# A change to a kernel

A Trainium2 kernel in raw Bass. Each change is traced through the code before it is run; then its result is given, and at the end why.

## The inputs

From the reference program:

~~~python
D_MODEL = 1024
BATCH = 1
SEQ = 256
DEPTH = 1
HEAD_DIM = 64
MIX_WIDTH = D_MODEL
ATTN_HEADS = 6
ATTN_KV_HEADS = 2
ATTN_GROUP = ATTN_HEADS // ATTN_KV_HEADS
ATTN_WIDTH = ATTN_HEADS * HEAD_DIM
ATTN_KV_WIDTH = ATTN_KV_HEADS * HEAD_DIM
WINDOW = 128
BLOCK_Q = 128
N_BUCKETS = 32
MAX_EXACT = N_BUCKETS // 2
MAX_DISTANCE = WINDOW
RWKV_HEADS = 6
RWKV_HEAD_DIM = 64
RWKV_WIDTH = RWKV_HEADS * RWKV_HEAD_DIM
D_DECAY_LORA = 32
D_AAA_LORA = 32
D_MV_LORA = 16
D_GATE_LORA = 64
RWKV_SHIFT_COLS = 3 * RWKV_WIDTH + D_DECAY_LORA + D_AAA_LORA + D_GATE_LORA
MEM_TOKENS = 256
MEM_HEADS = 4
MEM_WIDTH = MIX_WIDTH - ATTN_WIDTH - RWKV_WIDTH
IN_BASE = ATTN_WIDTH + 2 * ATTN_KV_WIDTH + RWKV_SHIFT_COLS + MEM_WIDTH
D_FF = 2816
CONV_WIDTH = 3
EPS = 1e-6
GN_EPS = 64e-5
L2_EPS = 1e-12
MOBA_HEADS = 8
MOBA_HEAD_DIM = 64
MOBA_BLOCK = 256
MOBA_TOPK = 3
MOBA_Q_CHUNK = 64
DIFF_HEADS = 4
DIFF_HEAD_DIM = 64
ATTN_Q_BLOCK = 128
ROPE_THETA = 10000.0
N_GROUPS = 4
EXPERT_TOPK = 2
def setup_inputs(seed=0):
    out = dict(first_inputs(seed))
    for name, value in second_inputs(seed + 1).items():
        if name != "x":
            out[name + "_2"] = value
    return out
def setup_inputs(seed=0):
    import zlib
    import numpy as np
    out = dict(_drawn_inputs(seed))
    spreads = {}
    factors = {'attn_q_norm': 3.748,
     'attn_k_norm': 3.945,
     'attn_sinks': 8.0,
     'rwkv_w2': 2.744,
     'rwkv_k_k': 3.917,
     'rwkv_ln_b': 7.286,
     'mem_norm_g': 5.857,
     'mem_q_norm': 8.0,
     'mem_k_norm': 8.0,
     'conv_b': 3.394,
     'b_ada_2': 3.362,
     'norm1_g_2': 8.0,
     'lambda_q1_2': 8.0,
     'lambda_k1_2': 8.0,
     'lambda_q2_2': 3.106,
     'lambda_k2_2': 7.409,
     'diff_subln_g_2': 8.0,
     'norm2_g_2': 7.447,
     'b_group_2': 8.0,
     'b_expert_2': 22.271,
     'final_g_2': 8.266}
    for name, (base, spread) in spreads.items():
        noise = np.random.default_rng([zlib.crc32(name.encode()), seed]).standard_normal(out[name].shape)
        drawn = base * np.exp(spread * noise) if base else spread * noise
        out[name] = jnp.asarray(drawn.astype(out[name].dtype))
    for name, factor in factors.items():
        out[name] = (out[name] * factor).astype(out[name].dtype)
    return out
~~~

## The kernel

This version passes the check below. Parts that the changes do not touch are left out, as marked.

~~~python
import math
import numpy as np
import concourse.bass as bass
from concourse import mybir
T = 256
D = 1024
NEG = -1.0e30
LAM0 = 0.8 - 0.6 * math.exp(-0.3 * 0)
NSLOT = 32
NE = 32
def const_layout():
    names = [("ident", 128), ("ones", 128), ("cos", 256), ("sin", 256),
# ... lines 13 to 15 left out
    at, off = {}, 0
    for n, w in names:
        at[n] = (off, w)
        off += w
    return at, off
def const_table():
    at, width = const_layout()
# ... lines 23 to 98 left out
    def wait_ge(self, sem, value):
        if self.seen.get(id(sem), 0) < value:
            self.eng.wait_ge(sem, value)
            self.seen[id(sem)] = value
def block_kernel(nc, A, out):
# ... lines 104 to 111 left out
    CL, CW = const_layout()
    CA, CT = CL["bo"][0], CL["turn"][0]
    BASE = 16512
    ctx = ExitStack()
    with ctx:
        s = {n: ctx.enter_context(nc.semaphore("s_" + n)) for n in SEMS}
        def sb(name, off, n, dt=F):
            if off + n > 53208:
                raise ValueError(name)
            return nc.alloc_sbuf_tensor_at(name, [128, n], dt, offset=BASE + 4 * off)[:, :]
        def v(ap, n):
            return ap.rearrange("p (n t) -> p n t", n=n)
# ... lines 124 to 126 left out
        psum = [psum_all[:, 512 * i:512 * i + 512] for i in range(8)]
# ... lines 128 to 130 left out
        cst = sb("cst", 24576, CA)
# ... lines 132 to 199 left out
        acc = [sb(f"acc{i}", o, 512) for i, o in enumerate((43568, 52400, 44080, 47264, 47776, 48288))]
# ... lines 201 to 220 left out
        rs3 = sb("rs3", 42144, 512)
        odr = [sb(f"odr{z}", 40096 + 1024 * z, 1024, R) for z in range(2)]
        more = [sb("w6", 36000, 4096), sb("w7", 48816, 4096), sb("w8", P1, 4096), sb("w9", 27808, 4096)]
        o_ = CL["OHB"][0]
        sgl = [cst[0:64, o_ + 256 * i:o_ + 256 * i + 256] for i in range(2)]
        hh = [cst[64:128, o_ + 256 * i:o_ + 256 * i + 256] for i in range(2)]
        gq2 = cst[:, CL["cos"][0]:CL["cos"][0] + 256]
        gt = sb("gt", 40096, 512)
# ... lines 229 to 235 stand in the diff
        tb = cst[:, o_ + 512:o_ + 648]
        turned_gs = [cst[:, o_ + 656 + 128 * i:o_ + 784 + 128 * i] for i in range(2)]
        nat, sumc, c36 = (cst[:, o_ + o:o_ + o + n] for o, n in ((912, 16), (928, 36), (964, 36)))
        shw = sb("shw", 42144, 288)
        ht3 = sb("ht3", 44704, 2048)
        ost = [sb(f"ost{i}", 44008 + 1024 * i, 1024) for i in range(2)]
        RT = sb("rout", 44008, 640)
        PwT = [sb(f"pwt{i}", 46128 + 256 * i, 256) for i in range(2)]
        xg = [sb(f"xg{i}", 46768 + 1024 * i, 1024) for i in range(2)]
        C = {n: cst[:, o:o + w] for n, (o, w) in CL.items() if o < CA}
        C.update({n: cst2[:, o - CA:o - CA + w] for n, (o, w) in CL.items() if CA <= o < CT})
# ... lines 247 to 264 left out
        for name, cnt in PARAMS:
            if not name:
                continue
            r0 = gpos[name]
            if name in ("attn_q_norm", "attn_k_norm", "mem_q_norm", "mem_k_norm"):
                for h in range(2):
                    plist.append((rows[r0 % 128:r0 % 128 + 1, 128 * (r0 // 128) + 64 * h:128 * (r0 // 128) + 64 * h + 64], A[name]))
                continue
            flat = A[name]
            if name == "conv_w":
                flat = flat.rearrange("a i (t p) -> (a i t) p", p=128)
            elif name == "rwkv_r_k":
# ... lines 277 to 295 left out
        def wcols(ap, c0, n, at=0):
# ... lines 297 to 300 left out
        w_in2, w_o2 = A["w_in_2"][0, :, :], A["w_out_2"][0, :, :]
        class Chunk:
            def __init__(self, name, parts, slot_no, before, tok):
                self.name, self.parts, self.slot_no, self.before, self.tok = name, parts, slot_no, before, tok
                self.ap = SLOTS[slot_no]
        SLOTS = slot + more
        chunks, held, counts = {}, {}, [0] * 10
        def place(name, slot_no, *parts):
            counts[slot_no] += 16 * len(parts)
            chunks[name] = Chunk(name, parts, slot_no, held.get(slot_no), (s[f"ring{slot_no}"], counts[slot_no]))
            held[slot_no] = name
# ... lines 312 to 317 left out
        for slot_no, (name, part) in [(0, (("in", 0), wcols(w_in[512:1024, :], 1664, 512, 2048))), (1, (("in", 1), wcols(w_in, 1024, 512))),
# ... lines 319 to 322 left out
            place(name, slot_no, part)
        ADA_ROWS = ((0, 3), (3, 6), (6, 8))
        def ada_rows(i, a, b):
            return lambda sl: v(sl[:, 0:512 * (b - a)], b - a), w_ada[128 * a:128 * b, 512 * i:512 * i + 512].rearrange("(k p) n -> p k n", p=128)
        ORD2 = (2, 0, 1, 3, 4, 5, 6, 7, 8, 9)
        late = [*[(("up", i), (wcols(w_up, 256 * i, 256), wcols(w_up, 2816 + 256 * i, 256, 2048))) for i in range(11)],
                *[(("down", i), (wcols(w_dn[512 * i:min(512 * i + 512, 2816), :], 0, 1024),)) for i in range(6)],
                *[(("in2", i), (wcols(w_in2, 512 * c, 512),)) for i, c in enumerate(ORD2)],
                (("pm", 0), (wcols(A["w_proj_moba_2"][0, :, :], 0, 1024),)), (("pd", 0), (wcols(A["w_proj_diff_2"][0, :, :], 0, 1024),)),
                *[(("out2", i), (wcols(w_o2, 512 * i, 512),)) for i in range(2)]]
        for i, (name, parts) in enumerate(late):
            if i == 11:
                for n in range(8, 12):
                    chunks["ada", n] = Chunk(("ada", n), [ada_rows(n, a, b) for a, b in ADA_ROWS], 1, held[1], (s["ada_w"], 48 * (n - 7)))
                    held[1] = ("ada", n)
            place(name, (2, 0, 1)[i % 3] if i < 11 else 1 if name == ("out2", 1) else 2 * (i % 2), *parts)
        EXS = (6, 8, 0, 7, 2, 1, 4, 5, 3, 9)
        def expert_parts(e):
            return [(lambda sl: v(sl, 8), A["w_gate_2"][0, e, :, :].rearrange("(p k) n -> p k n", p=128)),
# ... lines 342 to 367 stand in the diff
            w = chunks["down", c].ap[:, 0:1024 * k].rearrange("p (k n) -> p k n", k=k)
            halves += [(("down", c), w[:, :, 512 * z:512 * z + 512]) for z in range(2)] if c < 5 else [(("down", c), w)]
        for name, k in [(("in2", i), 8) for i in range(10)] + [(("pm", 0), 4), (("pd", 0), 4)] + [(("out2", i), 8) for i in range(2)]:
            n = 4096 // k
            halves += [(name, chunks[name].ap.rearrange("p (k n) -> p k n", k=k)[:, :, n // 2 * z:n // 2 * z + n // 2]) for z in range(2)]
        HALF0 = {"up": 0, "down": 22, "in2": 33, "pm": 53, "pd": 55, "out2": 57}
        def half_w(j):
            k = halves[j][1].shape[1]
            n = halves[j][1].shape[2]
            return [sp_r[j % 3][z][:, 0:k * n].rearrange("p (k n) -> p k n", k=k) for z in range(2)]
        def used(name):
            if name[0] in HALF0:
                return s["split"], 2 * (HALF0[name[0]] + 2 * name[1] + (1 if name == ("down", 5) else 2))
            if name[0] == "in":
                return {0: (s["qp"], 1), 1: (s["rp"], 3), 2: (s["qp"], 2), 3: (s["qp"], 4), 4: (s["rp"], 5)}[name[1]]
            if name[0] == "kv":
                return s["qp"], 6
            if name[0] == "ada":
                return ada_done(name[1]) if name[1] < 11 else (s["ada_sum"], 9)
            if name[0] == "out":
                return s["wo_mm"], 3 + name[1]
            if name == ("ex", 0, 0):
                return s["first"], 1
            return (s["m_dn"], name[1] + 1) if name[2] >= 2 else (s["m_gu"], name[1] + 1)
# ... lines 392 to 397 left out
        def mm(q, o, l, r, start=True, stop=True):
            return q.eng.matmul(o, l, r, start=start, stop=stop, skip_group_check=True)
        def pace(q, b, n, cols=256):
            for _ in range(n):
                mm(q, psum[b][:, 0:cols], ident, cst[:, 0:cols])
# ... lines 403 to 406 left out
        PAR = [(0, 0, 16), (0, 16, n_first), (1, 0, 128), (2, 0, n_par - 256)]
        def par_pe(q, i, b):
            r, _, n = PAR[i]
# ... lines 410 to 416 left out
        def norms_sc(q, n, src, rdy, junk):
            e = q.eng
            q.wait_ge(*rdy)
            for h in range(2):
                q.wait_ge(s["nsc"], 4 * n + h)
                e.activation(junk, src[:, h, :], ACT.Square, accum_out=nss[:, 2 * n + h:2 * n + h + 1]).then_inc(s["nsc"], 1)
        def roots_sc(q, n):
            e = q.eng
            for h in range(2):
                q.wait_ge(s["nve"], 6 * n + 2 * h + 2)
                e.activation(nss[:, 2 * n + h:2 * n + h + 1], nrr[:, 2 * n + h:2 * n + h + 1], ACT.Sqrt).then_inc(s["nsc"], 1)
        def norms_ve(q, n):
            e = q.eng
            for h in range(2):
                b = nrr[:, 2 * n + h:2 * n + h + 1]
                q.wait_ge(s["nsc"], 4 * n + h + 1)
# ... lines 433 to 435 left out
        def scaled_ve(q, n, src, dst):
            e = q.eng
            for h in range(2):
                q.wait_ge(s["nsc"], 4 * n + h + 3)
# ... lines 440 to 442 left out
        def norm_sc(q, n, src, rdy, junk, hs=(0, 1)):
            e = q.eng
            for h in hs:
                for w in rdy[h]:
                    q.wait_ge(*w)
                q.wait_ge(s["nsc"], 4 * n + 2 * h)
                e.activation(junk, src[:, h, :], ACT.Square, accum_out=nss[:, 2 * n + h:2 * n + h + 1]).then_inc(s["nsc"], 1)
                q.wait_ge(s["nve"], nve_of(n, h) + 2)
                e.activation(nss[:, 2 * n + h:2 * n + h + 1], nrr[:, 2 * n + h:2 * n + h + 1], ACT.Sqrt).then_inc(s["nsc"], 1)
        part_ss = sml(144, 4)
        def later_squares_sc(q, n, src, rdy, junk):
            q.wait_ge(s["nsc"], 4 * n + 2)
# ... lines 455 to 457 left out
            t.then_inc(s["nsc"], 1)
        def later_root_sc(q, n):
            q.wait_ge(s["nve"], nve_of(n, 1) + 2)
            q.eng.activation(nss[:, 2 * n + 1:2 * n + 2], nrr[:, 2 * n + 1:2 * n + 2], ACT.Sqrt, scale=1024.0).then_inc(s["nsc"], 1)
        def later_norm_ve(q, n, src, dst):
            e = q.eng
            a, b = nss[:, 2 * n + 1:2 * n + 2], nrr[:, 2 * n + 1:2 * n + 2]
            q.wait_ge(s["nsc"], 4 * n + 3)
# ... lines 466 to 468 left out
            q.wait_ge(s["nsc"], 4 * n + 4)
            for z in range(2):
                sl = slice(512 * z, 512 * z + 512)
                e.tensor_scalar(v(dst, 2)[:, 1, sl], src[:, 1, sl], a, None, MUL).then_inc(s["nve"], 1)
        def by_k(a):
            return a.rearrange("p (n k) -> p k n", k=8)
        def norm_ve(q, n, src, dst, after=(), hs=(0, 1), order=None):
# ... lines 476 to 478 left out
            for h in hs:
                a, b = nss[:, 2 * n + h:2 * n + h + 1], nrr[:, 2 * n + h:2 * n + h + 1]
                q.wait_ge(s["nsc"], 4 * n + 2 * h + 1)
# ... lines 482 to 484 left out
                q.wait_ge(s["nsc"], 4 * n + 2 * h + 2)
# ... lines 486 to 490 left out
        def feat_pe(q, n, src, freed, hs=(0, 1)):
# ... lines 492 to 503 left out
        def feat_ve(q, n, dst, gcol, sem, parts=None, hs=(0, 1)):
            e = q.eng
            for h in hs:
# ... lines 507 to 511 left out
                if parts is not None:
                    for k in range(0, 8, 4):
                        hi, lo = (v(p, 8)[:, k:k + 4, 128 * h:128 * h + 128] for p in parts)
                        q.wait_ge(s["nhi"], FIRST_PARTS + 4 * (n - 2) + 2 * h + k // 4 + 1)
                        e.tensor_tensor(lo, v(dst, 8)[:, k:k + 4, 128 * h:128 * h + 128], hi.bitcast(F), SUB).then_inc(s["nlo"], 1)
        def hi_sc(q, n, src, parts, sem, per, hs=(0, 1)):
            for h in hs:
                for k in range(0, 8, 4):
                    i = 2 * h + k // 4
                    sl = (slice(None), slice(k, k + 4), slice(128 * h, 128 * h + 128))
                    q.wait_ge(s[sem], per * (i + 1))
                    q.eng.activation(v(parts[0], 8)[sl], v(src, 8)[sl], ACT.Copy).then_inc(s["nhi"], 1)
# ... lines 524 to 533 left out
        W_HI = {9: 0, 4: 1, 5: 3, 6: 2, ("q", 0): 1, ("q", 1): 5, 0: 4, 1: 0}
# ... lines 535 to 540 left out
        def whole(ch, c0, r=False):
            return (slotr if r else slot)[ch.slot_no].rearrange("p (k n) -> p k n", k=8)[:, :, c0:c0 + 128]
        def w_hi_sc(q, w):
            ch, c0 = w_of(w)
            q.wait_ge(*ch.tok)
            if w in (9, ("q", 0), ("q", 1)):
                q.wait_ge(s["in_a"], 16)
# ... lines 548 to 551 left out
            if w == 0:
                q.wait_ge(s["nsc"], 6)
# ... lines 554 to 568 left out
        def split_pe(q, o, w, ks):
            ch, c0 = w_of(w)
            q.wait_ge(s["nlo"], HI_AT[w])
            hi, lo = v(w_hi[W_HI[w]], 8), whole(ch, c0, True)
# ... lines 573 to 575 left out
        def rpair_steps(q, n):
            b = n % 3
            take(q, b)
            for h, tile in enumerate(PAIRS[n]):
                c, c0 = R_AT[tile]
                ch = chunks["in", c]
                q.wait_ge(*ch.tok)
# ... lines 583 to 589 left out
        def first_pair_pe(q):
            take(q, 0)
            w = cols8(chunks["in", 0], 512)
            for z in range(2):
                q.wait_ge(*((s["in_a"], 16), chunks["in", 0].tok)[z])
# ... lines 595 to 620 left out
        QPAIRS = [(0, 1, ("in", 0), 256, 3), (2, 3, ("in", 3), 0, 1), (4, 5, ("in", 3), 256, 2), (6, 7, ("kv", 0), 0, 0)]
# ... lines 622 to 624 left out
        def qpair_pe(q, n):
            i, _, name, c0, b = QPAIRS[n]
            q.wait_ge(*chunks[name].tok)
# ... lines 628 to 639 left out
        def qpair_sc(q, n):
            i, _, _, _, b = QPAIRS[n]
# ... lines 642 to 739 left out
        def hsum_ve(q, n, b, dst, scale, eps, floor=None):
# ... lines 741 to 792 left out
        def ada_gp(q):
            e, w = q.eng, v(chunks["ada", 0].ap, 8)
            q.wait_ge(*chunks["ada", 0].tok)
# ... lines 796 to 810 left out
        def ada_ve(q, i):
            e, w = q.eng, v(chunks["ada", i].ap, 8)
            q.wait_ge(*chunks["ada", i].tok)
# ... lines 814 to 835 left out
        def ada_late_gp(q, n):
# ... lines 837 to 839 left out
            q.wait_ge(*(used(ch.before) if n == 0 else (s["ada_d"], 8 * i - 8 + ADA_ROWS[z][0])))
            q.eng.dma_start(dst(ch.ap), src).then_inc(ch.tok[0], 16)
        def ada_late_ve(q):
            for i in range(8, 12):
                ch, o = chunks["ada", i], lacc_of(i) if i > 9 else spare
                for z, (a, b) in enumerate(ADA_ROWS):
                    w = ch.parts[z][0](ch.ap)
                    q.wait_ge(ch.tok[0], ch.tok[1] - 16 * (2 - z))
# ... lines 848 to 1066 left out
        def lora_sc(q, z):
            p0, k_, dst, bn = LORA[z]
            for i in range(3):
                q.wait_ge(s["r_mm"], RN["lo", z, i])
# ... lines 1071 to 1219 left out
        def rwkv_pe(q):
# ... lines 1221 to 1259 left out
            for z, i in PAIRS64:
                sl = slot_of(0, z, i)
# ... lines 1262 to 1266 left out
            for lv in range(1, 6):
                for a in range(2):
# ... lines 1269 to 1272 left out
                    for g in range(2):
                        for i in range(3):
                            for half, k in ((LO, 2 * a + g), (HI, 2 * a + 1 - g))[::-1 if g else 1]:
                                sl = 3 * k + i
# ... lines 1277 to 1280 left out
                for a in range(2):
                    take(q, 4 + 2 * a)
                    take(q, 5 + 2 * a)
                    for g in range(2):
                        for i in range(3):
                            for y in range(2):
                                for half, k in ((LO, 2 * a + g), (HI, 2 * a + 1 - g))[::-1 if g else 1]:
                                    sl = 3 * k + i
# ... lines 1289 to 1295 left out
            for c in range(2):
# ... lines 1297 to 1300 left out
                for z, i in PAIRS64:
                    sl = slot_of(c, z, i)
# ... lines 1303 to 1320 left out
            def y_values(c, b):
                for n, (z, i) in enumerate(PAIRS64):
                    sl = slot_of(c, z, i)
                    o = 128 * i + 64 * z
                    mm(q, b[:, o:o + 64], MK[:, 256 * sl + 128:256 * sl + 256], VTv[:, c, i, 64 * z:64 * z + 64], n == 0, False)
            def y_sa(c, b):
                for z, i in PAIRS64:
                    sl = slot_of(c, z, i)
# ... lines 1329 to 1351 left out
            def rhs_values(z):
                for i in range(3):
                    sl = slot_of(1, z, i)
# ... lines 1355 to 1458 left out
        def rwkv_ve(q):
# ... lines 1460 to 1482 left out
            for c in range(2):
                for i in range(3):
                    for z in range(2):
                        sl = slot_of(c, z, i)
# ... lines 1487 to 1489 left out
                        e.copy_predicated(Mrb[:, 128 * sl:128 * sl + 128], i32(C["IU"]), b[:, 0:128]).then_inc(s["r_m"], 1)
                    yield
            for k in range(4):
                b = psum[4 + k][:, 0:384].rearrange("p (s z t) -> p s z t", s=3, z=2)
                sl = slice(3 * k, 3 * k + 3)
# ... lines 1495 to 1540 left out
        def wout_pe(q, h):
# ... lines 1542 to 1544 left out
            for c in range(2):
                w = v(chunks["out", c].ap, 8)
                q.wait_ge(*chunks["out", c].tok)
# ... lines 1548 to 1651 left out
        def split_sc(q, j, pieces=(0, 1)):
# ... lines 1653 to 1655 left out
            q.wait_ge(*chunks[name].tok)
            q.wait_ge(*(half_done(j - 3) if j > 2 else (s["npe"], 12) if j == 2 else (s["r_n"], 8)))
            for z in pieces:
                ks = ksplit(j)[z]
                q.eng.activation(half_w(j)[0][:, ks, :], src[:, ks, :], ACT.Copy).then_inc(s["hi"], 1)
        def split_ve(q, j, pieces=(0, 1)):
# ... lines 1662 to 1664 left out
            for z in pieces:
                ks = ksplit(j)[z]
                q.wait_ge(s["hi"], 2 * j + z + 1)
                q.eng.tensor_tensor(w[1][:, ks, :], src[:, ks, :], w[0][:, ks, :].bitcast(F), SUB).then_inc(s["split"], 1)
# ... lines 1669 to 1680 left out
        def fshift_ve(q, n, dst, gcol, shift, parts=None, hs=(0, 1), between=None):
            for h in hs:
                for z in range(2):
# ... lines 1684 to 1692 left out
                    if parts is not None:
                        hi, lo = (v(p, 8)[:, 4 * z:4 * z + 4, 128 * h:128 * h + 128] for p in parts)
                        q.wait_ge(s["nhi"], FIRST_PARTS + 4 * (n - 2) + i + 1)
                        q.eng.tensor_tensor(lo, v(dst, 8)[:, 4 * z:4 * z + 4, 128 * h:128 * h + 128], hi.bitcast(F), SUB).then_inc(s["nlo"], 1)
        def fshift_sc(q, n, dst, gcol, shift, parts=None, hs=(0, 1)):
            for h in hs:
                for z in range(2):
# ... lines 1700 to 1708 left out
                    if parts is not None:
                        q.wait_ge(s["fs_a" if z else "fs_v"], 2 * (n - 3) + h + 1)
                        q.eng.activation(v(parts[0], 8)[:, 4 * z:4 * z + 4, 128 * h:128 * h + 128], o, ACT.Copy).then_inc(s["nhi"], 1)
# ... lines 1712 to 1715 left out
        def up_pe(q):
            for j in range(22):
                q.wait_ge(s["split"], 2 * j + 2)
# ... lines 1719 to 1759 left out
        def down_pe(q, between):
# ... lines 1761 to 1768 left out
            for c in range(4):
                q.wait_ge(s["a_lo"], 2 * c + 2)
                for z in range(2):
                    q.wait_ge(s["split"], 2 * (22 + 2 * c + z) + 2)
# ... lines 1773 to 1775 left out
            for h in range(2):
                for z in range(2):
                    q.wait_ge(s["split"], 2 * (30 + z) + 2)
# ... lines 1779 to 1783 left out
                q.wait_ge(s["split"], 2 * 32 + 2)
# ... lines 1785 to 1853 left out
        def proj2_pe(q):
            for g in PIECES:
# ... lines 1856 to 1861 left out
                if h < 20:
                    j, b = 33 + h, psum[p_bank(h)]
                    if part < 2:
                        q.wait_ge(s["split"], 2 * j + 1 + part)
# ... lines 1866 to 1961 left out
        def proj2_ve(q, late_ada):
# ... lines 1963 to 1965 left out
            for g in PIECES:
# ... lines 1967 to 1977 left out
                if u is not None and UNITS2[u][0] == "moba":
                    kind, pr, blk, nk, w, P = unit2_of(u)
                    sl = (slice(None), pr, slice(128 * blk, 128 * blk + 128))
                    q.wait_ge(s["t_c"], u + 1)
                    e.tensor_tensor(omv[1][sl], psum[4][:, 0:128], omv[0][sl].bitcast(F), SUB).then_inc(s["t_l"], 1)
# ... lines 1983 to 2026 left out
        def merge_pe(q, z, src, ns=range(0, 8, 2)):
            for n in ns:
                j = 53 + 2 * z + n // 4
                q.wait_ge(s["split"], 2 * j + 2)
# ... lines 2031 to 2096 left out
        def out2_pe(q):
            for h in range(2):
                take(q, OB[h])
            for z in range(2):
                q.wait_ge(s["split"], 2 * (57 + z) + 2)
# ... lines 2102 to 2105 left out
            for h in range(2):
                free[OB[h]] = [(s["x_mix"], 2 * h + 1)]
                take(q, OB[2 + h])
                for z in range(2):
                    q.wait_ge(s["split"], 2 * (59 + z) + 2)
# ... lines 2111 to 2137 left out
                    e.tensor_tensor(o, o, gt[:, 0:w], ADD).then_inc(s["x_mix"], 1)
        w36v = v(w36, 8)
        rw = Count()
        def router_gp(q):
            e = q.eng
            q.wait_ge(s["od_sq"], 2)
            e.dma_start(w36v[:, :, 0:4], A["w_group_2"][0, :, :].rearrange("(k p) n -> p k n", p=128)).then_inc(s["rt"], 16)
            e.dma_start(w36v[:, :, 4:36], A["w_expert_2"][0, :, :].rearrange("(k p) n -> p k n", p=128)).then_inc(s["rt"], 16)
            e.dma_start(b36[0:1, 0:4], A["b_group_2"]).then_inc(s["rt"], 16)
# ... lines 2147 to 2153 stand in the diff
            o = ro[0]
            ro[0] += 2 * n
            return v(RT[:, o:o + 2 * n], 2)
        mxg, ohg, ktg, kmg, nmg, eeg, gw = rget(1), rget(4), rget(4), rget(1), rget(1), rget(4), rget(1)
        em, of = rget(32), rget(4)
        mx1, oh1, kt1, km1, nm1, ee1, zz1 = rget(1), rget(32), rget(32), rget(1), rget(1), rget(32), rget(1)
        mx2, oh2, kt2, km2, tot = rget(1), rget(32), rget(32), rget(1), rget(1)
        Aa, Ww, rk = (v(RK[:, 64 * i:64 * i + 64], 2) for i in range(3))
        em2 = rget(32)
        lgv = rget(36)
        lgp = v(psum[7][:, 64:136], 2)
        NAT, WGT, C36, HT67, LG = 2, 7, 8, 9, 11
        def nat_ve(q):
            q.wait_ge(s["rt"], 80)
            q.wait_ge(s["md"], 2)
            for z, src in enumerate((mods[:, 8:16], modc[:, 16:24])):
                q.eng.tensor_tensor(v(turned_gs[z], 16), v(tb[:, 0:128], 16), bc(src.unsqueeze(1), [128, 16, 8]), MUL).then_inc(s["rt_v"], rw.up())
        def nat_pe(q):
            q.wait_ge(s["rt_v"], NAT)
# ... lines 2173 to 2175 left out
            t.then_inc(s["rt_mm"], 1)
            free[6] = [(s["rt_v"], NAT + 1)]
        def weights36_ve(q):
            e, sv, tv = q.eng, s["rt_v"], v(shw, 8)
            q.wait_ge(s["rt_mm"], 1)
# ... lines 2181 to 2188 left out
        def c36_pe(q):
            q.wait_ge(s["rt_v"], WGT)
            mm(q, take(q, 7)[:, 0:36], ones, sumc).then_inc(s["rt_mm"], 1)
            free[7] = [(s["rt_v"], C36)]
        def c36_ve(q):
            q.wait_ge(s["rt_mm"], 2)
            q.eng.tensor_copy(c36, psum[7][:, 0:36]).then_inc(s["rt_v"], rw.up())
        PARTS = [(0, range(0, 4), 4, 2), (1, range(0, 4), 0, 4), (0, range(4, 8), 6, 6), (1, range(4, 6), 1, 8), (1, range(6, 8), 2, 10)]
        def part_of(n):
            h, ks, b, _ = PARTS[n]
# ... lines 2199 to 2212 left out
        def part_ve(q):
            dst, src = part_of(4)
            q.wait_ge(s["npe"], 21)
            q.eng.tensor_copy(dst, src).then_inc(s["rt_v"], rw.up())
        def logits_pe(q, h, ks):
            take(q, 7)
            for k in ks:
                q.wait_ge(*((s["rt_x"], (1, 3)[k // 4]) if h == 0 else (s["rt_x"], 2) if k < 4 else (s["rt_x"], 4) if k < 6 else (s["rt_v"], HT67)))
                t = mm(q, lgp[:, h, :], v(ht3, 8)[:, k, 128 * h:128 * h + 128], w36v[:, k, :], k == 0, k == 7)
            return t
        def rms_ve(q, h):
            e = q.eng
            a, b = nss[:, 8 + h:9 + h], nrr[:, 8 + h:9 + h]
            q.wait_ge(s["nsc"], 17 + 2 * h)
# ... lines 2227 to 2229 left out
        def x2_ve(q):
            q.wait_ge(s["nsc"], 18)
            q.eng.tensor_scalar(v(X2[:, 0:1024], 8), by_k(x[:, 0, :]), nss[:, 8:9], None, MUL).then_inc(s["nve"], 1)
        def x2_sc(q):
            q.wait_ge(s["nsc"], 20)
            q.wait_ge(s["o2_mm"], 5)
            q.eng.activation(v(X2[:, 1024:2048], 8), by_k(x[:, 1, :]), ACT.Copy, scale=nss[:, 9:10]).then_inc(s["nsc"], 1)
        def logits_ve(q):
            e = q.eng
            q.wait_ge(s["rt_mm"], 3)
            q.wait_ge(s["nsc"], 20)
            q.wait_ge(s["rt_v"], C36)
            for h in range(2):
                e.scalar_tensor_tensor(out=lgv[:, h, :], in0=lgp[:, h, :], scalar=nss[:, 8 + h:9 + h], in1=c36, op0=MUL, op1=ADD).then_inc(s["rt_v"], rw.up())
        def router_pe(q):
# ... lines 2245 to 2247 left out
            logits_pe(q, 1, range(4, 8)).then_inc(s["rt_mm"], 1)
# ... lines 2249 to 2252 left out
            t.then_inc(s["rt_mm"], 1)
# ... lines 2254 to 2257 left out
            mm(q, b[:, 32:64], ones, Aa[:, 0, :], False, True).then_inc(s["rt_mm"], 1)
            c = take(q, 6)
            mm(q, c[:, 0:32], ones, Aa[:, 0, :], True, False)
            mm(q, c[:, 0:32], ones, Aa[:, 1, :], False, True).then_inc(s["rt_mm"], 1)
# ... lines 2262 to 2276 left out
        def router_ve(q):
# ... lines 2278 to 2294 left out
            q.wait_ge(s["rt_mm"], 5)
# ... lines 2296 to 2299 left out
        def most_ve(q):
            q.wait_ge(s["rt_mm"], 6)
# ... lines 2302 to 2319 left out
        def router_sc(q):
            e = q.eng
            for n, (src, mx, nm, ee, zz) in enumerate(((lgv[:, :, 0:4], mxg, nmg, eeg, gw), (em, mx1, nm1, ee1, zz1))):
                q.wait_ge(s["rt_v"], LG + 7 + n)
# ... lines 2324 to 2328 left out
        xgv = [v(g, 8) for g in xg]
# ... lines 2330 to 2333 left out
        for e_ in range(NE):
            if e_ % 4 == 0:
                ORDER.append(("w", e_ // 4))
# ... lines 2337 to 2340 left out
        ROT = {k: 4 + n % 4 for n, k in enumerate(ORDER)}
        GK = (0, 4, 1, 5, 2, 6, 3, 7)
        def moe_sp(q, table):
            for e_ in range(NE):
                for z in range(3):
                    ch = table["ex", e_, z]
                    if ch.before is not None:
                        q.wait_ge(*ch.before)
                    for dst, src in ch.parts:
                        q.eng.dma_start(dst(ch.ap), src).then_inc(ch.tok[0], 16)
        def moe_pe(q, table, first):
            fr = {b: list(free[b]) if first else [] for b in range(8)}
# ... lines 2353 to 2356 left out
            def gather(n):
# ... lines 2358 to 2360 left out
                q.wait_ge(s["m_P"], m + 1)
                q.wait_ge(s["nsc"], 21)
# ... lines 2363 to 2365 left out
                fr[b] = [(s["m_xg_v" if n % 2 else "m_xg_a"], n // 2 + 1)]
            def weights(m):
                b = ROT["w", m]
                q.wait_ge(s["m_pw_v"], m + 1)
                bank(b)
                for i in range(2):
                    t = q.eng.transpose(psum[b][:, 128 * i:128 * i + 128], Pw[:, 128 * i:128 * i + 128], ident)
                t.then_inc(s["m_pw_t"], 1)
                fr[b] = [(s["m_pw"], m + 1)]
# ... lines 2375 to 2386 stand in the diff
                q.wait_ge(*cu.tok)
# ... lines 2388 to 2395 stand in the diff
                        down_products(0)
                t.then_inc(s["m_gu"], 1)
                fr[b] = [(s["m_hh"], e_ + 1)]
            def first_gate_up():
                for z in range(2):
                    ch, o = table["ex", 0, z], bank(4 + 2 * z)
                    q.wait_ge(*ch.tok)
                    for k in range(4):
                        q.wait_ge(s["m_xg_a"], k + 1)
                        q.wait_ge(s["m_xg_v"], k + 1)
                        for j in range(4):
                            kj = 4 * (j // 2) + k
                            w = v(ch.ap, 8)[:, kj, :].rearrange("p (n z c) -> p z n c", z=2, c=2)[:, j % 2, :, :]
                            t = mm(q, o[32 * j:32 * j + 32, 0:256], xgv[0][:, kj, 0:32], w, k == 0, k == 3)
                    t.then_inc(s["m_gu" if z else "first"], 1)
                fr[4] = fr[6] = [(s["m_hh"], 1)]
            def down_turn(e_):
                i = e_ % 2
                q.wait_ge(s["m_hh"], e_ + 1)
                bank(6)
                for c in range(2):
                    t = q.eng.transpose(psum[6][:, 64 * c:64 * c + 64], hh[i].rearrange("p (n c) -> p c n", c=2)[:, c, :], ident[64:128, 64:128])
                t.then_inc(s["m_tr"], 1)
                fr[6] = [(s["m_ht"], e_ + 1)]
            def down_products(e_):
# ... lines 2421 to 2428 stand in the diff
                    q.wait_ge(*cd[f * len(cd) // 4].tok)
                    o = 64 * (f % 2) + 32 * (f // 2)
                    for j in range(4):
                        t = mm(q, psum[7][32 * j:32 * j + 32, 0:256], hts[i][:, o:o + 32], wd[f][:, 256 * j:256 * j + 256], f == 0, f == 3)
                t.then_inc(s["m_dn"], 1)
                fr[7] = [(s["m_os"], 4 * e_ + 4 if e_ < NE - 2 else 4 * NE - 7)]
            def down(e_):
                down_turn(e_)
                down_products(e_)
            def gain():
                q.wait_ge(s["gb"], 96)
                for z in range(2):
                    o = bank(6 - z)
                    for n in range(4):
                        r = 4 * z + n
                        t = mm(q, o[:, 128 * n:128 * n + 128], bc(ident[0:8, r:r + 1], [8, 128]), gf8[0:8, :])
# ... lines 2445 to 2465 left out
            def combine4(i):
                q.wait_ge(s["m_pw"], 9)
                q.wait_ge(s["m_os"], 4 * NE - 7 + i)
# ... lines 2469 to 2505 left out
        def moe_sc(q, first):
            e = q.eng
            def gather(n):
# ... lines 2509 to 2512 left out
                if n >= 16:
                    q.wait_ge(s["m_gu"], 4 * (n // 8) - 4)
                e.activation(xgv[n // 8 % 2][:, k, :], psum[ROT["g", n]][:, 0:128], ACT.Identity, scale=mods[:, 8 + k:9 + k],
                             bias=modc[:, 16 + k:17 + k]).then_inc(s["m_xg_a"], 1)
            def gate_up(e_):
                i = e_ % 2
                q.wait_ge(s["m_gu"], e_ + 1)
                q.wait_ge(s["m_hh"], 1 if first and e_ == 1 else e_ - 1)
                e.activation(sgl[i], psum[4 + e_ % 2][0:64, 0:256], ACT.Silu).then_inc(s["m_sg"], 1)
            def first_gate_up():
# ... lines 2523 to 2526 left out
                q.wait_ge(s["m_gu"], 1)
# ... lines 2528 to 2538 left out
            for e_ in range(NE - 3):
# ... lines 2540 to 2549 left out
                if e_ == NE - 4:
                    q.wait_ge(s["m_pw_t"], 9)
                    q.wait_ge(s["m_gu"], 28)
# ... lines 2553 to 2556 left out
            if first:
                q.wait_ge(s["first"], 6)
                for z in range(2):
                    e.activation(gf[:, 512 * z:512 * z + 512], psum[6 - z], ACT.Copy).then_inc(s["first"], 1)
# ... lines 2561 to 2564 left out
            q.wait_ge(s["m_ht"], NE)
            e.activation(sml(116, 1), ones[:, 0:1], ACT.Sqrt)
        def moe_ve(q, first):
# ... lines 2568 to 2574 left out
            def places(m):
                q.wait_ge(s["m_pw_v"], m - 1)
                q.wait_ge(s["m_g_mm"], 8 * m - 8)
                e.tensor_tensor(Pv[m % 2], bc(rk[:, :, 4 * m:4 * m + 4].unsqueeze(3), [128, 2, 4, 32]),
                                bc(C["iota"].unsqueeze(1).unsqueeze(1), [128, 2, 4, 32]), EQ).then_inc(s["m_P"], 1)
            def weights(m):
                q.wait_ge(s["m_P"], m + 1)
# ... lines 2582 to 2587 left out
            def gather(n):
# ... lines 2589 to 2592 left out
                if n >= 16:
                    q.wait_ge(s["m_gu"], 4 * (n // 8) - 4)
                e.tensor_scalar(xgv[n // 8 % 2][:, k, :], psum[ROT["g", n]][:, 0:128], mods[:, 8 + k:9 + k], modc[:, 16 + k:17 + k], MUL, ADD).then_inc(s["m_xg_v"], 1)
# ... lines 2596 to 2602 left out
                e.tensor_tensor(sgl[0], psum[4][0:64, 0:256], sgl[0], ADD).then_inc(s["first"], 1)
                q.wait_ge(s["first"], 4)
                e.tensor_tensor(sgl[1], psum[6][0:64, 0:256], sgl[1], ADD).then_inc(s["first"], 1)
# ... lines 2606 to 2615 left out
            def output(e_):
                g, r = e_ // 4, 32 * (e_ % 4)
                q.wait_ge(s["m_dn"], e_ + 1)
                if e_ > NE - 3:
                    q.wait_ge(s["m_gu"], 28)
                    e.tensor_tensor(ost4[e_ - NE + 2], psum[7][:, 0:256], gq2, MUL).then_inc(s["m_os"], 1)
# ... lines 2622 to 2663 left out
        def rounds(q, body, me, last=None):
# ... lines 2665 to 2667 left out
            with eng.If(n > NSLOT):
# ... lines 2669 to 2683 left out
                if last is not None:
# ... lines 2685 to 2694 left out
        def final_ve(q, again_=0):
            e = q.eng
            for i in range(2):
# ... lines 2698 to 2704 left out
                e.scalar_tensor_tensor(out=x[:, i, :], in0=half_banks(i), scalar=fr_[:, i:i + 1], in1=gf, op0=MUL, op1=MUL).then_inc(s["f_v"], 1)
        block = ctx.enter_context(nc.Block())
        @block.sync
        def _(e):
            q = Queue(e)
            e.dma_start(x, A["x"].rearrange("a (b p) d -> p (a b) d", p=128)).then_inc(s["x_io"], 16)
            e.dma_start(ident, A["consts"][:, 0:128]).then_inc(s["cst"], 16)
            in_a, in_a_src = wcols(w_in[0:512, :], 1664, 512)
            e.dma_start(in_a(chunks["in", 0].ap), in_a_src).then_inc(s["in_a"], 16)
            for ch in chunks.values():
                if ch.name == ("in", 1):
                    for d, src in plist1[N_ACT:]:
                        e.dma_start(d, src).then_inc(s["par1"], 16)
                if ch.name == ("in", 2):
                    e.dma_start(v(Xm, 2), A["mem"].rearrange("a (b p) d -> p (a b) d", p=128)).then_inc(s["mem"], 16)
                    e.dma_start(cst[:, 128:CA], A["consts"][:, 128:CA]).then_inc(s["cst2"], 16)
                    e.dma_start(cst2, A["consts"][:, CA:CT]).then_inc(s["cst2"], 16)
# ... lines 2722 to 2745 stand in the diff
                elif ch.slot_no == 8:
                    q.wait_ge(*half_done(52))
                elif ch.slot_no == 9:
                    q.wait_ge(s["ada"], 6)
                    q.wait_ge(s["x_mix"], 10)
                    q.wait_ge(s["rt_mm"], 4)
                    q.wait_ge(s["nsc"], 21)
                elif ch.slot_no == 7:
                    q.wait_ge(s["mg_mm"], 4)
                    q.wait_ge(s["od_lo"], 4)
                if ch.slot_no == 6:
                    for w in ALL2 if ch.name[0] == "ex" else [(s["r_n"], 8), (s["a1_c"], NA)]:
                        q.wait_ge(*w)
                for dst, src in ch.parts:
                    e.dma_start(dst(ch.ap), src).then_inc(ch.tok[0], 16)
# ... lines 2761 to 2767 left out
        def _(e):
# ... lines 2769 to 2844 left out
        def _(e):
# ... lines 2846 to 2931 left out
        def _(e):
# ... lines 2933 to 2938 left out
            q.wait_ge(*chunks["in", 1].tok)
# ... lines 2940 to 2943 left out
            e.dma_start(gb[0], bc(A["b_ada_2"][:, 2048:3072], [128, 1024])).then_inc(s["gb"], 16)
            for j in range(4):
                e.dma_start(gq[32 * j:32 * j + 32, :], bc(A["b_ada_2"][:, 5120 + 256 * j:5376 + 256 * j], [32, 256])).then_inc(s["gb"], 16)
# ... lines 2947 to 2965 left out
        def _(e):
# ... lines 2967 to 2970 left out
            q.wait_ge(s["cst"], 16)
# ... lines 2972 to 2974 left out
            q.wait_ge(s["nsc"], 1)
            pace(q, 4, 3, 128)
            q.wait_ge(s["nsc"], 2)
# ... lines 2978 to 3055 left out
~~~

## The check

Each version is built for the chip and then run in the instruction-level simulator with its race detector on. The run must end, and the outputs must be finite and agree with the reference within bounds. A version can fail by a data race, a semaphore race, a deadlock, NaN or inf, wrong values, a read of memory that it has not written, or a refusal by the build. The simulator fills memory that was never written with NaN and refuses most reads of bytes that still belong to an earlier tile.

## Change 1, to the kernel above

~~~diff
--- before.py
+++ after.py
@@ -229,7 +229,7 @@
         hts = [sb(f"hts{i}", 40096 + 128 * i, 128) for i in range(2)]
         Pw = sb("pw", 40352, 256)
         junk3 = sb("junk3", 40608, 1024)
-        gf8, gf, gf_ = sb("gf8", 46640, 128), sb("gf", 27808, 1024), sb("wx", 40608, 1024)
+        gf8, gf = sb("gf8", 46640, 128), sb("gf", 40608, 1024)
         X2 = sb("x2", 41632, 2048)
         w36, b36 = (cst[:, CL["sin"][0] + o:CL["sin"][0] + o + n] for o, n in ((0, 288), (288, 40)))
         Pl = [sb("pl0", 43680, 256), sb("pl1", 52912, 256)]
@@ -342,26 +342,30 @@
                     (lambda sl: v(sl, 8), A["w_up_2"][0, e, :, :].rearrange("(p k) n -> p k n", p=128)),
                     (lambda sl: sl, A["w_down_2"][0, e, :, :].rearrange("(p c) n -> p (c n)", c=4))]
         order = [(e_, z) for e_ in range(NE - 2) for z in range(3)] + [(NE - 2, 0), (NE - 2, 1), (NE - 1, 0), (NE - 1, 1), (NE - 2, 2)]
-        extra = [gf_[:, 0:512], gf_[:, 512:1024], cst[:, CL["sin"][0]:CL["sin"][0] + 512], cst[:, o_ + 512:o_ + 1024]]
-        def three_up():
-            src = A["w_up_2"][0, 3, :, :].rearrange("(p k) n -> p (k n)", p=128)
-            place(("ex", 3, 1), EXS[0], (lambda sl: gf_, src[:, 0:1024]), (lambda sl: extra[2], src[:, 1024:1536]),
-                  (lambda sl: extra[3], src[:, 1536:2048]), (lambda sl: sl[:, 0:2048], src[:, 2048:4096]))
-        def three_down():
-            src = A["w_down_2"][0, 3, :, :].rearrange("(p c) n -> p (c n)", c=4)
-            place(("ex", 3, 2), EXS[1], (lambda sl: SLOTS[EXS[0]][:, 2048:4096], src[:, 0:2048]), (lambda sl: sl[:, 0:2048], src[:, 2048:4096]))
-            held[EXS[0]] = ("ex", 3, 2)
+        RUNS = [(40608, 1024), (45032, 1024), (24576 + o_ + 512, 512), (26880, 512), (24576 + CL["sin"][0], 640), (46384, 384)]
+        def run_parts():
+            src, at = A["w_up_2"][0, 3, :, :].rearrange("(p k) n -> p (k n)", p=128), 0
+            for i, (o, n) in enumerate(RUNS):
+                dst = sb(f"run{i}", o, n)
+                yield (lambda sl, dst=dst: dst), src[:, at:at + n]
+                at += n
+        def run_columns(a, b):
+            got, at = [], 0
+            for i, (o, n) in enumerate(RUNS):
+                lo, hi = max(a, at), min(b, at + n)
+                if lo < hi:
+                    got.append(sb(f"run{i}_{a}", o + lo - at, hi - lo))
+                at += n
+            return got
         for n, (e_, z) in enumerate(order):
             if (e_, z) == (3, 1):
-                three_up()
-            elif (e_, z) == (3, 2):
-                three_down()
+                chunks["ex", 3, 1] = Chunk(("ex", 3, 1), list(run_parts()), 0, None, (s["in_a"], 16 + 16 * len(RUNS)))
             else:
-                place(("ex", e_, z), EXS[n % 10], expert_parts(e_)[z])
+                place(("ex", e_, z), EXS[(n if n < 10 else n - 1) % 10], expert_parts(e_)[z])
         def last_rows(z):
             return (lambda sl: sl[:, 0:2048]), A["w_down_2"][0, NE - 1, 256 * z:256 * z + 256, :].rearrange("(p c) n -> p (c n)", c=2)
         for z in range(2):
-            place(("ex", NE - 1, 2 + z), EXS[(len(order) + z) % 10], last_rows(z))
+            place(("ex", NE - 1, 2 + z), EXS[(len(order) - 1 + z) % 10], last_rows(z))
         halves = [(("up", c), chunks["up", c].ap[:, 2048 * z:2048 * z + 2048].rearrange("p (k n) -> p k n", k=8)) for c in range(11) for z in range(2)]
         for c in range(6):
             k = 4 if c < 5 else 2
@@ -2147,7 +2151,7 @@
             e.dma_start(b36[0:1, 4:36], A["b_expert_2"]).then_inc(s["rt"], 16)
             q.wait_ge(s["od_mm"], 4)
             e.dma_start(tb, A["consts"][:, CT:CW]).then_inc(s["rt"], 16)
-            q.wait_ge(s["rt_mm"], 3)
+            q.wait_ge(s["m_gu"], 4)
             e.dma_start(gf8[0:8, :], A["final_g_2"].rearrange("(a d) -> a d", a=8)).then_inc(s["gb"], 16)
         ro = [0]
         def rget(n):
@@ -2375,12 +2379,14 @@
             def gate_up(e_):
                 b = 4 + e_ % 2
                 cg, cu = table["ex", e_, 0], table["ex", e_, 1]
-                wg, wu = ([w[:, k, :] for k in range(8)] for w in (v(cg.ap, 8), v(cu.ap, 8)))
+                wg, wu = ([[w[:, k, :]] for k in range(8)] for w in (v(cg.ap, 8), v(cu.ap, 8)))
                 if first and e_ == 3:
-                    wu = extra + wu[0:4]
+                    wu = [run_columns(512 * k, 512 * k + 512) for k in range(8)]
                 split = ("ex", e_, 3) in table
                 def columns(w, k, z):
-                    return w[k][:, 256 * z:256 * z + 256] if split else w[k].rearrange("p (n z c) -> p z n c", z=2, c=2)[:, z, :, :]
+                    if split:
+                        return [w[k][0][:, 256 * z:256 * z + 256]]
+                    return [a.rearrange("p (n z c) -> p z n c", z=2, c=2)[:, z, :, :] for a in w[k]]
                 q.wait_ge(s["m_xg_v"], 4 * (e_ // 4) + 4)
                 q.wait_ge(s["m_xg_a"], 4 * (e_ // 4) + 4)
                 q.wait_ge(*cg.tok)
@@ -2388,8 +2394,11 @@
                 bank(b)
                 for k in range(8):
                     for j in range(4):
-                        t = mm(q, psum[b][32 * j:32 * j + 32, 0:256], xgv[e_ // 4 % 2][:, k, 32 * (e_ % 4):32 * (e_ % 4) + 32],
-                               columns(wg if j < 2 else wu, k, j % 2), k == 0, k == 7)
+                        at = 0
+                        for w in columns(wg if j < 2 else wu, k, j % 2):
+                            n = 256 if split else 2 * w.shape[1]
+                            t = mm(q, psum[b][32 * j:32 * j + 32, at:at + n], xgv[e_ // 4 % 2][:, k, 32 * (e_ % 4):32 * (e_ % 4) + 32], w, k == 0, k == 7)
+                            at += n
                     if first and e_ == 1 and k == 3:
                         down_turn(0)
                     if first and e_ == 1 and k == 4:
@@ -2421,8 +2430,6 @@
                 i = e_ % 2
                 cd = [table["ex", e_, 2 + z] for z in range(2 if ("ex", e_, 3) in table else 1)]
                 wd = [v(d.ap, 4)[:, f, :] for d in cd for f in range(4 // len(cd))]
-                if first and e_ == 3:
-                    wd = [v(SLOTS[EXS[0]], 4)[:, 2, :], v(SLOTS[EXS[0]], 4)[:, 3, :], wd[0], wd[1]]
                 q.wait_ge(s["m_ht"], e_ + 1)
                 bank(7)
                 for f in range(4):
@@ -2722,24 +2729,10 @@
                 if ch.name in ADA_LATE:
                     continue
                 if ch.name == ("ex", 3, 1):
-                    q.wait_ge(*chunks["ex", 0, 0].tok)
-                    q.wait_ge(s["m_P"], 1)
-                    q.wait_ge(s["nsc"], 21)
-                    for dst, src in ch.parts[0:3]:
-                        e.dma_start(dst(ch.ap), src).then_inc(ch.tok[0], 16)
-                    q.wait_ge(*used(ch.before))
-                    dst, src = ch.parts[3]
-                    e.dma_start(dst(ch.ap), src).then_inc(ch.tok[0], 16)
-                    continue
-                if ch.name == ("ex", 3, 2):
-                    q.wait_ge(*chunks["ex", 0, 1].tok)
-                    dst, src = ch.parts[0]
-                    e.dma_start(dst(ch.ap), src).then_inc(ch.tok[0], 16)
-                    q.wait_ge(*used(ch.before))
-                    dst, src = ch.parts[1]
-                    e.dma_start(dst(ch.ap), src).then_inc(ch.tok[0], 16)
-                    continue
-                if ch.before is not None:
+                    q.wait_ge(s["nsc"], 20)
+                    q.wait_ge(s["rt_v"], LG)
+                    q.wait_ge(s["rt_mm"], 5)
+                elif ch.before is not None:
                     q.wait_ge(*used(ch.before))
                 elif ch.slot_no in (3, 4, 5):
                     q.wait_ge(s["o2_mm"], {4: 2, 5: 4, 3: 5}[ch.slot_no])
~~~

### Trace

1. Hunks in order.
 - (a) `gf` moves from word 27808 (inside slot 9) to 40608..41632. `gf_` goes.
 - (b) Expert 3's up weights go to six `RUNS` areas, with token `in_a` 112. `("ex",3,2)` becomes an ordinary chunk. The slot rotation is shifted by one after n = 10.
 - (c) The `gf8` load waits `m_gu` 4 instead of `rt_mm` 3.
 - (d) `gate_up` takes lists of column pieces per k.
 - (e) `down_products` loses its expert 3 case.
 - (f) The sync queue's two special branches become one set of waits: `nsc` 20, `rt_v` 11, `rt_mm` 5.

2. Run sizes and split. 1024+1024+512+512+640+384 = 4096, equal to the row of `(p k n)`. The boundaries are 0, 1024, 2048, 2560, 3072, 3712, 4096.
 For k=0, `run_columns(0,512)` gives one piece at 40608. For k=3 (1536..2048) it gives one piece at 45032+512. For k=6 (3072..3584) it gives one piece in run 4. For k=7 (3584..4096) it gives 128 columns of run 4 at offset 512, then 384 of run 5.
 Names such as `run4_3584` and `run5_3584` differ, and `first and e_ == 3` makes the calls once. The load writes the same bytes in the same order under `run{i}`.

3. Matmul pieces. `a.rearrange("p (n z c) -> p z n c", z=2, c=2)[:, z]` on 128 columns gives [128,32,2], so `n = 2 * w.shape[1]` = 64 and `at` runs 0..64. On 384 columns it gives 192, written to 64..256. An ordinary k gives n=128, hence 256 columns.
 In a split expert, `[w[k][0][:, 256*z:...]]` with n=256 keeps the old operand. Is accumulation damaged by two matmuls at k=7? Both have start False. The only start comes at k=0 over all 256 columns of that quadrant, so the has_written bits are set there; by the Trainium skill's PSUM page, later matmuls then add. Each j has its own 32-partition quadrant, and the two pieces use disjoint columns, so the sums are right.

4. Rotation. n=0..9 use `EXS[0..9]`. n=10 takes no place, n=11 takes `EXS[0]` = 6 with `before` `("ex",0,0)`, and n=12 takes slot 8 before (0,1). n=94 takes `EXS[93%10]` = `EXS[3]`. `len(order)` is 95, so the last rows take indices 94 and 95, mod 10 = 4 and 5. The sequence has no hole.
 `used(("ex",0,0))` is `first` 1, raised by `first_gate_up` at z=0. Then come `m_gu` 1 and `m_dn` 1. Does the sync queue block what the PE needs? Before the first such wait, experts 0 to 2 and (3,0), (3,1) have all been issued, so `first` 1 needs nothing later on that queue.
 Expert 3's down chunk is whole in slot 6, and `wd` from `v(d.ap,4)` now suits it.

5. The `("ex",3,1)` branch. Its `slot_no` is 0 and it is not in `held`, so no `before` can name it. After the three waits it skips the `elif` chain and the slot 6 test, and all six parts are issued by the common loop with +16 each: 16 + 96 = 112, as `tok` says.
 Could earlier waits on `in_a` 16 be met by the new increments? The printed ones stand early on the PE and Scalar queues. The new DMAs come after `rt_mm` 5 (a PE increment) and `nsc` 20 (a Scalar increment), both past those waits. All six completions share one total, and only that total is awaited, as the DMA page asks. The PE's `seen` is 16 at most, so the wait for 112 is emitted.

6. Former contents of runs 0 and 1.
 Run 0 (40608..41632) lies on `junk3` and on parts of `odr`. `junk3` appears to serve the squares. Norm 4 raises `nsc` to 17 and 19 for squares and to 18 and 20 for roots, so 20 covers the squares. `odr` belongs to the merge, before x is mixed and squared. `X2` starts at 41632, so `nsc` 21 is not needed for it.
 Run 1 (45032..46056) lies on `ht3` (44704..46752) and on `ost[1]`. The last printed `ht3` reader is `logits_pe(q, 1, range(4, 8))`, at `rt_mm` 3, below 5. RT sums to 574 words (44008..44582), clear of it. If `ost[1]` serves group 1, its first write follows `m_dn` 5, after expert 3's gate-up on the PE; the indexing line is left out.

7. Run 5 (46384..46768) covers `PwT[1]` (46384..46640), the tail of `ht3`, and `gf8` (46640..46768). Can `gf8` arrive before expert 3 reads? The new wait `m_gu` 4 answers: `first_gate_up` gives 1, and gate-ups 1, 2 and 3 give 2, 3 and 4, so the last read has completed.
 Can `PwT[1]` be filled early? It is the output of `weights(1)`, whose transposes come from the PE at bank `ROT["w",1]`; `ORDER` puts ("w",1) at expert 4. TensorE matmuls complete in program order, so a copy behind `m_pw_t` 2 follows gate-up 3. The PE loop itself is left out. `PwT[0]` (46128..46384) lies between runs 1 and 5.

8. The constant areas. Run 2 covers `tb`, `turned_gs`, `nat`, `sumc`, `c36`. The last printed read is `logits_ve`, whose two increments take `rt_v` from 9 to 11 = LG, so that wait closes run 2. Run 4 covers `w36` and `b36` (the sine columns 0..328) and goes on to 640. `w36` is closed by `rt_mm` 3 and so by 5.
 What lies in the sine area's 512..640 and in run 3 (26880..27392)? The layout is left out. `C["iota"]` is read by `places` for all groups, so an iota there would be destroyed. `rt_mm` 5 follows the hidden matmuls before `mm(q, b[:, 32:64], ones, ...)`, which would cover a ranking constant. This stays open, with no printed line showing a fault.

9. `gf` at 40608. It is written by Scalar after `first` 6, raised by `gain`, which waits `gb` 96: 16 + 64 + 16, the last from `gf8` after `m_gu` 4. So the write to `gf` follows expert 3's reads of run 0. Does a later square use `junk3` and spoil it? The final squares are left out; no printed line does so. Slot 9 may now be reloaded freely.

10. The GpSimd queue now stays at `m_gu` 4 before the `gf8` load. Would later work there be needed by experts 0 to 3? The printed `gq` and `gb` loads stand elsewhere on it, and only `gain` is shown waiting for `gf8`. The order after `router_gp` is left out, so a cycle is possible but not shown.

11. Weighing. Arithmetic, rotation, token and overlaps close on printed lines. What remains are the unseen constants under runs 3 and 4, the final junk buffer and the GpSimd tail. The riskiest new access is run 5 against `gf8`, closed by `q.wait_ge(s["m_gu"], 4)`. The forecast is a pass; the likeliest failure otherwise would be an overwritten constant or `gf`, seen as a race or as wrong values.

Verdict before the run: it passes the check (chance of passing: 75 in 100).

### Result

The version read memory that it had not written, or went out of bounds.

~~~text
RuntimeError: Attempt to read data for sbuf tensor run0_0_9354 (id: 167) accessed memory that's potentially conflicting with
  - run0_204 (line 121, 
~~~

## Trying a fix

The message refuses a read through tensor `run0_0_9354` (id 167), because its bytes conflict with `run0_204`; line 121 belongs to the latter and is the `return nc.alloc_sbuf_tensor_at(...)` of `sb`. The rest is cut. `run_parts` allocates `run0` at 40608 and the load writes through it. `run_columns(0, 512)` then allocates a second tensor, `run0_0`, at the same address, and expert 3's gate-up reads that one. Equal addresses do not make it the same tensor: the bytes still belong to `run0`. The change's `got.append(sb(...))` set this off; the removed `extra` took slices of the written `gf_`. Every run has the same slip. A repair must allocate each run once and hand slices of it to the matmuls; ordering waits cannot help.

~~~diff
--- before.py
+++ after.py
@@ -344,8 +344,9 @@
         order = [(e_, z) for e_ in range(NE - 2) for z in range(3)] + [(NE - 2, 0), (NE - 2, 1), (NE - 1, 0), (NE - 1, 1), (NE - 2, 2)]
         RUNS = [(40608, 1024), (45032, 1024), (24576 + o_ + 512, 512), (26880, 512), (24576 + CL["sin"][0], 640), (46384, 384)]
+        run_tiles = [sb(f"run{i}", o, n) for i, (o, n) in enumerate(RUNS)]
         def run_parts():
             src, at = A["w_up_2"][0, 3, :, :].rearrange("(p k) n -> p (k n)", p=128), 0
             for i, (o, n) in enumerate(RUNS):
-                dst = sb(f"run{i}", o, n)
+                dst = run_tiles[i]
                 yield (lambda sl, dst=dst: dst), src[:, at:at + n]
                 at += n
@@ -355,5 +356,5 @@
                 lo, hi = max(a, at), min(b, at + n)
                 if lo < hi:
-                    got.append(sb(f"run{i}_{a}", o + lo - at, hi - lo))
+                    got.append(run_tiles[i][:, lo - at:hi - at])
                 at += n
             return got
~~~

The load and all nine column pieces now go through the same six tensors, so the read meets bytes of its own tensor. Offsets are unchanged: k=7 still takes columns 512 to 640 of run 4 and all 384 of run 5. No space, count or wait changes. The remaining risk was hidden by the early stop: a constant still needed under runs 3 or 4, or a later use of `gf`'s area. A pass is likelier than not. Chance of passing: 80 in 100.

The patched version passed the check.

The run confirms that one tensor per run satisfies the check. It was not run on a chip, where equal addresses leave the program unchanged, so only the check is quieted. No overlap and no part of the change is given up. "must allocate each run once" is too strong: nine loads through the piece tensors, with the `in_a` total raised to 160, would also match reads to writes.

## Why change 1 failed

The check's text decides: most reads must go through the tensor that owns the bytes, this one included. Before the change, `extra` was sliced from `gf_` and `cst`, the objects that the load wrote through. The piece offsets, `o + lo - at`, already named the loaded addresses, and the PE waits for `in_a` 112, so by the code and the Trainium skill's DMA page a chip would read the right bytes; not run.

The trace in hindsight. Step 2 went wrong. It noted "Names such as `run4_3584` and `run5_3584` differ" and took distinct names as harmless, checking only for a name collision; then "The load writes the same bytes in the same order under `run{i}`" was allowed to settle the read, though the read goes under other names. The printed `sb` and the check's text on bytes of an earlier tile were enough to see it.

Step 11 named hidden constants, the final junk buffer and the GpSimd tail as the open risks; the patched version keeps the same areas and waits, so none of these fails this check. Its "overlaps close" judged addresses and time, never ownership; "on printed lines" was too much as well, since steps 6 and 7 rest in part on lines left out and step 8 left two areas open. It also named run 5 against `gf8` as the riskiest new access, but the access that failed was the read of run 0 through its second tensor. The 4096 total, slot indices 94 and 95 and token 112 hold when recounted.

To carry over. When a change builds views with an allocating helper such as `sb`, check that each read uses the tensor object, or a slice of it, that the load wrote; this simulator refuses most reads under a new name while the bytes still belong to the earlier tensor, even at equal addresses.
